# A change to a kernel

A Trainium2 kernel in raw Bass. Each change is traced through the code before it is run; then its result is given, and at the end why.

## The inputs

From the reference program:

~~~python
D_MODEL = 1024
BATCH = 1
SEQ = 256
DEPTH = 1
POOL_WINDOWS = (2, 4, 8, 16)
POOL_GROUPS = len(POOL_WINDOWS)
POOL_GROUP_W = 128
POOL_W = POOL_GROUPS * POOL_GROUP_W
GDN_HEADS = 8
GDN_DK = 128
GDN_DV = 128
GDN_W = GDN_HEADS * GDN_DK
GDN_CONV = 4
GDN_CHUNK = 64
N_BRANCH = 2
IN_SPLITS = (POOL_W,
             POOL_W + 3 * GDN_W,
             POOL_W + 4 * GDN_W,
             POOL_W + 4 * GDN_W + GDN_HEADS,
             POOL_W + 4 * GDN_W + 2 * GDN_HEADS)
IN_W = POOL_W + 4 * GDN_W + 2 * GDN_HEADS + N_BRANCH * D_MODEL
N_EXPERTS = 32
TOP_K = 4
EXPERT_HIDDEN = D_MODEL
SWIGLU_LIMIT = 7.0
SWIGLU_ALPHA = 1.702
MOE_BLOCK = 128
RMS_EPS = 1e-6
ADA_INIT_SCALE = 0.5
kernel_name = "hybrid_pool_gdn_moe_adaln"
_drawn_inputs = setup_inputs
def setup_inputs(seed: int = 0) -> dict:
    key = jax.random.key(seed)
    ks = jax.random.split(key, 26)
    L, D = DEPTH, D_MODEL
    nrm = lambda k, shape: jax.random.normal(k, shape, jnp.float32)
    fan = lambda k, shape, fan_in: nrm(k, shape) * fan_in ** -0.5
    dt = jnp.exp(jax.random.uniform(ks[11], (L, GDN_HEADS), jnp.float32,
                                    minval=math.log(1e-3), maxval=math.log(1e-1)))
    return {
        "x": nrm(ks[0], (BATCH, SEQ, D)),
        "c": nrm(ks[1], (BATCH, D)),
        "ada_w": fan(ks[2], (L, D, 6 * D), D) * ADA_INIT_SCALE,
        "ada_b": 0.01 * nrm(ks[3], (L, 6 * D)),
        "norm_mix_g": 1.0 + 0.05 * nrm(ks[4], (L, D)),
        "norm_ffn_g": 1.0 + 0.05 * nrm(ks[5], (L, D)),
        "w_in": fan(ks[6], (L, D, IN_W), D),
        "conv_w": fan(ks[7], (L, GDN_CONV, 3 * GDN_W), GDN_CONV),
        "pool_w": fan(ks[8], (L, POOL_GROUPS, POOL_GROUP_W, POOL_GROUP_W), POOL_GROUP_W),
        "pool_scale": 1.0 + 0.05 * nrm(ks[9], (L, POOL_W)),
        "a_log": jnp.log(jax.random.uniform(ks[10], (L, GDN_HEADS), jnp.float32, minval=1.0, maxval=16.0)),
        "dt_bias": dt + jnp.log(-jnp.expm1(-dt)),
        "gdn_norm_g": 1.0 + 0.05 * nrm(ks[12], (L, GDN_DV)),
        "w_pool_out": fan(ks[13], (L, POOL_W, D), POOL_W),
        "w_gdn_out": fan(ks[14], (L, GDN_W, D), GDN_W),
        "w_out": fan(ks[15], (L, D, D), D),
        "router_w": fan(ks[16], (L, D, N_EXPERTS), D),
        "router_b": 0.01 * nrm(ks[17], (L, N_EXPERTS)),
        "exp_w1": fan(ks[18], (L, N_EXPERTS, D, 2 * EXPERT_HIDDEN), D),
        "exp_b1": 0.01 * nrm(ks[19], (L, N_EXPERTS, 2 * EXPERT_HIDDEN)),
        "exp_w2": fan(ks[20], (L, N_EXPERTS, EXPERT_HIDDEN, D), EXPERT_HIDDEN),
        "exp_b2": 0.01 * nrm(ks[21], (L, N_EXPERTS, D)),
        "final_norm_g": 1.0 + 0.05 * nrm(ks[22], (D,)),
    }
def setup_inputs(seed=0):
    import zlib
    import numpy as np
    out = dict(_drawn_inputs(seed))
    spreads = {}
    factors = {'ada_b': 3.364,
     'norm_mix_g': 3.447,
     'pool_scale': 5.152,
     'a_log': 3.572,
     'gdn_norm_g': 7.455,
     'router_b': 49.232,
     'exp_b1': 64.0,
     'exp_b2': 64.0,
     'norm_ffn_g': 8.0}
    for name, (base, spread) in spreads.items():
        noise = np.random.default_rng([zlib.crc32(name.encode()), seed]).standard_normal(out[name].shape)
        drawn = base * np.exp(spread * noise) if base else spread * noise
        out[name] = __import__('jax').numpy.asarray(drawn.astype(out[name].dtype))
    for name, factor in factors.items():
        out[name] = (out[name] * factor).astype(out[name].dtype)
    return out
~~~

## The kernel

This version passes the check below. Parts that the changes do not touch are left out, as marked.

~~~python
from contextlib import ExitStack
import numpy as np
import concourse.bass as bass
from concourse import mybir
F32 = mybir.dt.float32
I32 = mybir.dt.int32
U32 = mybir.dt.uint32
ALU = mybir.AluOpType
ACT = mybir.ActivationFunctionType
AX = mybir.AxisListType
P = 128
D = 1024
S = 256
T = S // P
KC = D // P
HEADS = 8
# ... lines 17 to 20 left out
WINDOWS = (2, 4, 8, 16)
POOL_W = 512
GDN_W = 1024
TAPS = 4
E = 32
TOPK = 4
SLOTS = 64
MAX_BLOCKS = E + TOPK * S // SLOTS
RING = 6
CW = 512
EPS = 1e-6
LIMIT = 7.0
ALPHA = 1.702
COL_POOL = 0
COL_QKV = POOL_W
COL_Z = COL_QKV + 3 * GDN_W
COL_BA = COL_Z + GDN_W
COL_GATE = COL_BA + 2 * HEADS
ROW_C = 0
ROW_ADA_B = 8
ROW_G1 = 56
ROW_G2 = 64
ROW_POOL = 72
ROW_GDN = 76
ROWS = 77
CONST = {}
_at = 0
# ... lines 48 to 54 stand in the diff
def constants():
    c = np.zeros((P, CONST_W), np.float32)
    r, q = np.meshgrid(np.arange(P), np.arange(P), indexing="ij")
    near = (r // HALF == q // HALF) & (r <= q)
    def put(name, a):
        o, w = CONST[name]
        c[:, o:o + w] = a
    put("ident", r == q)
    put("ones", 1.0)
    put("causal", r <= q)
    put("near", near)
    put("cross", np.where(q < HALF, -1.0 * ((r > q) & (r < HALF)), 1.0 * near))
    put("strict", r > q)
    put("before", r < q)
    for s in LEVELS:
        off = (r // (2 * s) == q // (2 * s)) & (q // s % 2 == 1) & (r // s % 2 == 0)
        put(f"off{s}T", off)
    put("octs", r // OCT == q // OCT)
    put("lane", r[:, :OCT] % OCT == q[:, :OCT])
    put("iota", np.arange(S + 1))
# ... lines 75 to 80 stand in the diff
    put("count", np.concatenate([1.0 / np.minimum(t + 1, w) for w in WINDOWS]))
    return c
def program(nc, x, c, ada_w, ada_b, norm_mix_g, norm_ffn_g, w_in, conv_w, pool_w, pool_scale, a_log,
            dt_bias, gdn_norm_g, w_pool_out, w_gdn_out, w_out, router_w, router_b, exp_w1, exp_b1,
            exp_w2, exp_b2, final_norm_g, const, out):
    with ExitStack() as ctx:
        ctx.enter_context(nc.allow_non_contiguous_dma(reason="small parameter rows"))
        def sb(name, shape, dt=F32):
            return ctx.enter_context(nc.sbuf_tensor(name, shape, dt))
        def sem(name):
            return ctx.enter_context(nc.semaphore(name))
        ring = sb("ring", [P, RING, KC, CW])
        consts = sb("consts", [P, CONST_W])
        region_x = sb("region_x", [P, 2048])
        region_h = sb("region_h", [P, 2048])
        qkv = sb("qkv", [P, 24, S])
        region_y = sb("region_y", [P, KC, S])
        region_z = sb("region_z", [P, HEADS, S])
        work = sb("work", [P, 9728])
        cols = sb("cols", [P, ROWS])
        conv_cols = sb("conv_cols", [P, TAPS, 24])
        mod = sb("mod", [P, 48])
        scale1 = sb("scale1", [P, KC])
        scale2 = sb("scale2", [P, KC])
        c_act = sb("c_act", [P, KC])
        rw = sb("rw", [P, KC, E])
        rb = sb("rb", [P, E])
        stat = sb("stat", [P, 2, 4])
        heads_in = sb("heads_in", [P, 12, T, HEADS])
        top = sb("top", [P, T, 8])
        top_i = sb("top_i", [P, T, 8], U32)
        small = sb("small", [P, 48])
        blocks_i = sb("blocks_i", [1, 2 * P + E], I32)
        def const_tile(name):
            o, w = CONST[name]
            return consts[:, o:o + w]
        ident = const_tile("ident")
        ones = const_tile("ones")
        def over_heads(tile):
            return tile.unsqueeze(1).to_broadcast([P, HG, P])
        def per_head(a):
            return a.unsqueeze(2).to_broadcast([P, HG, P])
        xt = region_x[:, :].rearrange("p (t d) -> p t d", t=T)
        hT = region_h[:, :].rearrange("p (c s) -> p c s", c=KC)
        q_of, k_of, v_of = (qkv[:, i * HEADS:(i + 1) * HEADS, :] for i in range(3))
        BETA, APLUS, MAG, EMAG, ONEP, LN1P, G, GC, GCX, EG, KDF, BEG = range(12)
        sq = work[:, 0:4096].rearrange("p (i n) -> p i n", i=8)
        norms = work[:, 0:S]
        u_pool = work[:, 4096:5120].rearrange("p (g s) -> p g s", g=4)
        pool_a = work[:, 5120:6144].rearrange("p (g s) -> p g s", g=4)
        pool_b = work[:, 6144:7168].rearrange("p (g s) -> p g s", g=4)
        y_pool = work[:, 7168:8192].rearrange("p (g s) -> p g s", g=4)
        pw = work[:, 8192:8704].rearrange("p (g n) -> p g n", g=4)
# ... lines 134 to 139 stand in the diff
            return tensor[:, i * 1024:(i + 1) * 1024].rearrange("p (t h n) -> p t h n", t=T, h=HG)
        decay = matrices(region_x, 0)
        decayT = matrices(region_x, 1)
        lT, inv, invT, prod, off, eg_row, vb, kbg, kdec = (matrices(work, i) for i in range(9))
        oct_of = prod[:, 0].rearrange("p h n -> p (h n)").rearrange("p (t h i j) -> p t h i j", t=T, h=HG, i=OCT)
        oct_tiles = prod[:, 1].rearrange("p h n -> p (h n)")
        oct_l = oct_tiles[:, 0:64].rearrange("p (t h j) -> p t h j", t=T, h=HG)
        oct_inv = oct_tiles[:, 64:128].rearrange("p (t h j) -> p t h j", t=T, h=HG)
        oct_all = oct_tiles[:, 64:128].rearrange("p (b j) -> p b j", j=OCT)
        oct_step = oct_tiles[:, 128:192].rearrange("p (b j) -> p b j", j=OCT)
        state = work[:, 9216:9728].rearrange("p (h n) -> p h n", h=HG)
        o_nat = qkv[:, 16:24, :].rearrange("p (g a) s -> p g (a s)", g=2) \
            .rearrange("p g (t h n) -> p g t h n", t=T, h=HG)
        o_flat = qkv[:, 16:24, :].rearrange("p (b a) s -> p b (a s)", b=4)
        o_sq = work[:, 0:2048].rearrange("p (b n) -> p b n", b=4)
        gate1 = k_of
        xn2 = k_of.rearrange("p h s -> p (h s)").rearrange("p (t d) -> p t d", t=T)
        x1T = hT
        mixed = k_of.rearrange("p (n a) s -> p n (a s)", n=4)
        scale_row, shift_row = (q_of[:, 4 * i:4 * i + 4, :].rearrange("p a s -> p (a s)") for i in range(2))
        gt1_row = work[:, 5120:6144]
        h2 = v_of.rearrange("p h s -> p (h s)").rearrange("p (t d) -> p t d", t=T)
        m = 0
        def take(n, parts=P):
            nonlocal m
            a = work[0:parts, m:m + n]
            m += n
# ... lines 167 to 188 left out
        blocks_row = b8[0:E, 768:896]
# ... lines 190 to 192 left out
        counts_e = b8[0:E, 964:966]
# ... lines 194 to 200 left out
        bank = [ctx.enter_context(nc.psum_tensor(f"bank{i}", [P, 512], F32)) for i in range(8)]
# ... lines 202 to 209 left out
        c_in = sem("c_in")
        tables_in = sem("tables_in")
        x_in = sem("x_in")
        early_in = sem("early_in")
        b_in = sem("b_in")
        fin_in = sem("fin_in")
        out_done = sem("out_done")
        landed = [sem(f"landed{i}") for i in range(RING)]
        used = [sem(f"used{i}") for i in range(RING)]
        vec_chain = sem("vec_chain")
        pe_c = sem("pe_c")
        act_adarow = sem("act_adarow")
        pe_adacol = sem("pe_adacol")
        pe_rows = sem("pe_rows")
        vec_cols = sem("vec_cols")
        vec_eps = sem("vec_eps")
        act_c = sem("act_c")
        act_xsq = sem("act_xsq")
        vec_xn = sem("vec_xn")
        pe_xT = sem("pe_xT")
        vec_adastep = sem("vec_adastep")
        vec_ada = sem("vec_ada")
        pe_ada = sem("pe_ada")
        vec_hT = sem("vec_hT")
        pe_pair = sem("pe_pair")
        vec_pair = sem("vec_pair")
# ... lines 236 to 241 stand in the diff
        vec_pooled = sem("vec_pooled")
        pe_ypool = sem("pe_ypool")
        vec_ypool = sem("vec_ypool")
        pool_sq = sem("pool_sq")
        pe_ssq = sem("pe_ssq")
        act_norm = sem("act_norm")
        vec_rnorm = sem("vec_rnorm")
        pe_norm = sem("pe_norm")
        vec_norm = sem("vec_norm")
        vec_g = sem("vec_g")
        vec_beg = sem("vec_beg")
        pe_g = sem("pe_g")
        vec_diag = sem("vec_diag")
        pe_grow = sem("pe_grow")
        pe_kk = sem("pe_kk")
        vec_darg = sem("vec_darg")
        act_decay = sem("act_decay")
        pool_decay = sem("pool_decay")
        vec_l = sem("vec_l")
        pe_nat = sem("pe_nat")
        act_nat2 = sem("act_nat2")
        pe_lT = sem("pe_lT")
        vec_lT = sem("vec_lT")
        pool_off = sem("pool_off")
        vec_inv = sem("vec_inv")
        vec_oct = sem("vec_oct")
# ... lines 268 to 344 left out
        def cut(w, lo, n=CW):
            return w[0, :, lo:lo + n].rearrange("(c p) n -> p c n", p=P)
# ... lines 347 to 350 left out
        for i in range(6):
            chunks += [("qkv", cut(w_in, COL_QKV + CW * i)), ("ada2", cut(ada_w, CW * (4 + i)))]
        chunks += [("ada2", cut(ada_w, CW * 10)), ("pool", cut(w_in, COL_POOL)), ("ada2", cut(ada_w, CW * 11))]
        chunks += [("gate0", cut(w_in, COL_GATE + CW * i)) for i in range(2)]
        chunks += [("pool_out", w_pool_out[0].rearrange("(c p) n -> p c n", p=P))]
        chunks += [("z", cut(w_in, COL_Z + CW * i)) for i in range(2)]
        chunks += [("gate1", cut(w_in, COL_GATE + D + CW * i)) for i in range(2)]
        chunks += [("gdn_out", cut(w_gdn_out, CW * i)) for i in range(2)]
        chunks += [("w_out", cut(w_out, CW * i)) for i in range(2)]
# ... lines 360 to 370 left out
        def further_blocks(eng, body):
            eng.wait_ge(vec_route, 1)
            count = eng.value_load(blocks_i[0:1, 2 * P + E - 1:2 * P + E], min_val=E, max_val=MAX_BLOCKS)
            with eng.Fori(1, count) as n:
                body(n)
            return count
# ... lines 377 to 379 left out
        def expert_of(eng, n):
            return eng.value_load(blocks_i[0:1, bass.ds(n, 1)], min_val=0, max_val=E - 1)
        def first_block_of(eng, e):
            return eng.value_load(blocks_i[0:1, bass.ds(e + (2 * P - 1), 1)], min_val=1, max_val=MAX_BLOCKS - 1)
        def start_of(eng, n):
            return eng.value_load(blocks_i[0:1, bass.ds(n + P, 1)], min_val=0, max_val=S - SLOTS)
        @block.sync
        def _(sp):
# ... lines 388 to 391 left out
            for n, (kind, src) in enumerate(chunks):
                if n >= RING:
                    sp.wait_ge(used[n % RING], n // RING)
                dst = ring[:, n % RING, :, :]
                if kind in parts_of:
                    dst = slot_as(n % RING, parts_of[kind])
                sp.dma_start(dst, src).then_inc(landed[n % RING], 16)
                if n == RING - 1:
                    sp.dma_start(consts[:, 2 * P:CONST_W], const[:, 2 * P:CONST_W]).then_inc(tables_in, 16)
            def stream(e, blocks_before):
                for s in range(RING):
                    src = w1_dram[e, :, 2 * s:2 * s + 2, :] if s < 4 else w2_dram[e, s - 4]
                    sp.wait_ge(used[s], blocks_before + USES)
                    sp.dma_start(slot_as(s, 2), src).then_inc(landed[s], 16)
            stream(0, 0)
            sp.wait_ge(vec_x1, 4)
            for i in range(2):
                at = slice(i * SLOTS, i * SLOTS + E)
                sp.dma_start(b1_rows[at, :], exp_b1[0][:, i * D:(i + 1) * D]).then_inc(b_in, 16)
                sp.dma_start(b2_rows[at, :], exp_b2[0][:, i * 512:(i + 1) * 512]).then_inc(b_in, 16)
            sp.dma_start(fin_g, final_norm_g.partition_broadcast(P)).then_inc(fin_in, 16)
            sp.wait_ge(vec_route, 1)
            with sp.Fori(1, E) as e:
                stream(e, first_block_of(sp, e))
            for t in range(T):
                sp.wait_ge(vec_out, t + 1)
                sp.dma_start(out[0, t * P:(t + 1) * P, :], fin[:, t, :]).then_inc(out_done, 16)
            sp.wait_ge(out_done, 16 * T)
        @block.gpsimd
        def _(pool):
            pool.wait_ge(vec_hT, 1)
            pool.dma_start(pw, pool_w[0].rearrange("g p n -> p g n")).then_inc(early_in, 16)
            pool.dma_start(wba, cut(w_in, COL_BA, 2 * HEADS)).then_inc(early_in, 16)
            pool.dma_start(small[:, 0:8], dt_bias[0].partition_broadcast(P)).then_inc(early_in, 16)
            pool.dma_start(small[:, 8:16], a_log[0].partition_broadcast(P)).then_inc(early_in, 16)
            pool.dma_start(rb[:, :], router_b[0].partition_broadcast(P)).then_inc(early_in, 16)
            pool.dma_start(rw[:, :, :], router_w[0].rearrange("(c p) n -> p c n", p=P)).then_inc(early_in, 16)
            for i in range(8):
                pool.wait_ge(act_silu, i + 1)
                src = qkv[:, 2 * i:2 * i + 2, :].rearrange("p a s -> p (a s)")
                nc.gpsimd.tensor_tensor(sq[:, i, :], src, src, ALU.mult).then_inc(pool_sq, 1)
            for g in range(2):
                for t in range(T):
                    b = 2 * g + t
                    pool.wait_ge(act_decay, b + 1)
                    nc.gpsimd.tensor_tensor(decay[:, t], decay[:, t], over_heads(const_tile("strict")), ALU.mult)
                    nc.gpsimd.tensor_tensor(decayT[:, t], decayT[:, t], over_heads(const_tile("causal")),
                                            ALU.mult).then_inc(pool_decay, 1)
                for t in range(T):
                    pool.wait_ge(vec_l, 2 * g + t + 1)
                    nc.gpsimd.tensor_tensor(inv[:, t], decay[:, t], over_heads(const_tile("octs")),
                                            ALU.mult).then_inc(pool_off, 1)
                for i, s in enumerate(LEVELS):
                    for t in range(T):
                        if i:
                            pool.wait_ge(pe_prod, 8 * g + 2 * (i - 1) + t + 1)
                        else:
                            pool.wait_ge(vec_lT, 2 * g + t + 1)
                        nc.gpsimd.tensor_tensor(off[:, t], lT[:, t], over_heads(const_tile(f"off{s}T")),
                                                ALU.mult).then_inc(pool_off, 1)
            pool.wait_ge(vec_w, 2)
            for b in range(4):
                pool.wait_ge(vec_o, b + 1)
                nc.gpsimd.tensor_tensor(o_sq[:, b, :], o_flat[:, b, :], o_flat[:, b, :], ALU.mult).then_inc(pool_osq, 1)
            pool.wait_ge(act_spread, 4)
            pool.wait_ge(vec_h2, 1)
            nc.gpsimd.tensor_tensor(h2[:, 0, :], h2[:, 0, :], shift_row, ALU.add).then_inc(pool_h2, 1)
        @block.scalar
        def _(act):
            act.dma_start(rows[ROW_ADA_B:ROW_ADA_B + 48, :],
                          ada_b.rearrange("l (r n) -> (l r) n", n=P)).then_inc(rows_in, 16)
            for j in range(TAPS):
                act.dma_start(conv_rows[24 * j:24 * j + 24, :],
                              conv_w[0, j, :].rearrange("(r n) -> r n", n=P)).then_inc(rows_in, 16)
            for row, src, n in ((ROW_G1, norm_mix_g, 8), (ROW_G2, norm_ffn_g, 8), (ROW_POOL, pool_scale, 4),
                                (ROW_GDN, gdn_norm_g, 1)):
                act.dma_start(rows[row:row + n, :], src.rearrange("l (r n) -> (l r) n", n=P)).then_inc(rows_in, 16)
            act.wait_ge(pe_c, 1)
            nc.scalar.activation(c_act[:, :], bank[7][:, 0:8], ACT.Silu).then_inc(act_c, 1)
            act.wait_ge(x_in, 16 * T)
            for t in range(T):
                nc.scalar.activation(region_y[:, 4 * t:4 * t + 4, :].rearrange("p c s -> p (c s)"), xt[:, t, :],
                                     ACT.Square, accum_out=stat[:, 0, t:t + 1]).then_inc(act_xsq, 1)
            act.wait_ge(act_xsq, 2)
            act.wait_ge(vec_eps, 1)
            nc.scalar.activation(stat[:, 0, 2:4], stat[:, 0, 0:2], ACT.Sqrt, scale=1.0 / D,
                                 bias=small[:, 16:17]).then_inc(act_xsq, 1)
# ... lines 479 to 484 stand in the diff
            act.wait_ge(pe_ba, 1)
            act.wait_ge(vec_ba, 1)
            nc.scalar.activation(heads_in[:, BETA], bank[4][:, 0:32].rearrange("p (t n) -> p t n", t=T)[:, :, 0:8],
                                 ACT.Sigmoid).then_inc(act_ba, 1)
            for i in range(4):
                if i == 2:
                    act.wait_ge(vec_ba, 2)
                    nc.scalar.activation(heads_in[:, EMAG], heads_in[:, MAG], ACT.Exp, scale=-1.0)
                    nc.scalar.activation(small[:, 24:32], small[:, 8:16], ACT.Exp).then_inc(act_ba, 1)
                act.wait_ge(pe_pair, 14 + i + 1)
                nc.scalar.activation(region_y[:, 2 * i:2 * i + 2, :], pair((14 + i) % 4),
                                     ACT.Sigmoid).then_inc(act_pair, 1)
            act.wait_ge(pe_ssq, 1)
            nc.scalar.activation(norms, bank[4][:, 0:S], ACT.Sqrt, scale=const_tile("qscale"),
                                 bias=small[:, 17:18]).then_inc(act_norm, 1)
            act.wait_ge(vec_g, 2)
            nc.scalar.activation(heads_in[:, EG:KDF + 1], heads_in[:, EG:KDF + 1], ACT.Exp).then_inc(act_ba, 1)
            def z_copy(i):
                act.wait_ge(pe_z, i + 1)
                nc.scalar.activation(region_z[:, 2 * i:2 * i + 2, :], pair(7), ACT.Silu).then_inc(act_z, 1)
            def gate1_copy(i):
                act.wait_ge(pe_gate1, i + 1)
                nc.scalar.activation(gate1[:, 2 * i:2 * i + 2, :], pair(6 + i % 2), ACT.Sigmoid).then_inc(act_gate1, 1)
            for g in range(2):
                for t in range(T):
                    b = 2 * g + t
# ... lines 511 to 514 left out
                def gt1_copy(i):
                    act.wait_ge(pe_spread, i + 2)
                    nc.scalar.activation(gt1_row[:, i * 512:(i + 1) * 512], bank[6][:, :],
                                         ACT.Copy).then_inc(act_gt1, 1)
# ... lines 519 to 522 left out
                for t in range(T):
                    act.wait_ge(pe_nat, 2 * g + t + 1)
                    for out_, b, what in ((kbg if t else kdec, 3 * t + 1, BEG if t else KDF), (vb, 3 * t + 2, BETA)):
                        for h in range(HG):
                            ins = nc.scalar.activation(out_[:, t, h], quad(b)[:, h], ACT.Copy,
# ... lines 528 to 531 left out
                for t in range(T):
                    act.wait_ge(pe_invT, 2 * g + t + 1)
                    nc.scalar.activation(invT[:, t], quad(3 * t + 2), ACT.Copy).then_inc(act_invT, 1)
                for i, s in enumerate(LEVELS):
                    for t in range(T):
                        act.wait_ge(pe_prod, 8 * g + 2 * i + t + 1)
                        if s < HALF:
                            ins = nc.scalar.activation(prod[:, t], quad(3 * t + 1), ACT.Copy)
                        else:
                            ins = nc.scalar.activation(prod[HALF:P, t, :, 0:HALF], quad(3 * t + 1)[HALF:P, :, 0:HALF],
                                                       ACT.Copy)
                        ins.then_inc(act_prod, 1)
                for t in range(T):
                    act.wait_ge(pe_uw, 2 * g + t + 1)
                    nc.scalar.activation(vb[:, t], quad(3 * t), ACT.Copy).then_inc(act_u, 1)
# ... lines 547 to 550 left out
                for h in range(HG):
                    ins = nc.scalar.activation(o_nat[:, g, 1, h], quad(3)[:, h], ACT.Copy,
# ... lines 553 to 564 left out
            for i, row in enumerate((scale_row, shift_row)):
                act.wait_ge(pe_spread, i + 4)
                for h in range(2):
                    at = slice(h * SLOTS, (h + 1) * SLOTS)
                    nc.scalar.activation(row.rearrange("q (c p) -> q p c", c=KC)[:, at, :],
                                         bank[4 + 2 * i + h][:, :].rearrange("q (p c) -> q p c", c=KC),
                                         ACT.Copy).then_inc(act_spread, 1)
# ... lines 572 to 575 left out
            def copy_x1T(n):
                act.wait_ge(pe_x1T, n + 1)
                nc.scalar.activation(x1T[:, 4 * (n % 2):4 * (n % 2) + 4, (n // 2) * P:(n // 2 + 1) * P],
                                     bank[n][:, :].rearrange("p (f s) -> p f s", f=4), ACT.Copy).then_inc(act_x1T, 1)
# ... lines 580 to 594 left out
            nc.scalar.activation(gt2_row, bank[6][:, :], ACT.Copy).then_inc(act_gt2, 1)
            act.wait_ge(vec_logits, 2)
            nc.scalar.activation(expw[:, :, 0:4], expw[:, :, 0:4], ACT.Exp).then_inc(act_top, 1)
            def gathered(m):
                act.wait_ge(pe_gather, m + 1)
                at_least(act, pe_xturn, m)
                nc.scalar.activation(x_nat, bank[3][:, :], ACT.Copy).then_inc(act_xnat, 1)
            def turned_x(m):
                act.wait_ge(pe_xturn, m + 1)
                nc.scalar.activation(xT.rearrange("p c a s -> p (c a s)"), bank[3][:, :], ACT.Copy).then_inc(act_xT, 1)
            def turned_act(n, b):
                act.wait_ge(pe_actT, 2 * n + b + 1)
                nc.scalar.activation(actT[:, b].rearrange("p c a s -> p (c a s)"), bank[b][:, 0:256],
                                     ACT.Copy).then_inc(act_actT, 1)
            def serve(n):
# ... lines 610 to 615 left out
                nc.scalar.activation(wselT, bank[2][:, 0:T * P], ACT.Copy).then_inc(act_selT, 1)
# ... lines 617 to 633 left out
        def _(pe):
# ... lines 635 to 642 left out
            def project(out_ap, n, j, rhs, kc=KC, w=None, each=None):
# ... lines 644 to 651 left out
            def ada_rows(q):
                arrived(q)
                w = slot_as(q % RING, 2)
                for i in range(2):
                    for j in range(4):
                        mm = nc.tensor.matmul(bank[5][32 * j:32 * j + 32, :],
                                              c_act[:, 2 * q + i:2 * q + i + 1].to_broadcast([P, 32]),
# ... lines 659 to 667 left out
            for f in range(KC):
# ... lines 669 to 688 left out
                    if j == 0:
                        mm.then_inc(used[slot], 1)
                mm.then_inc(pe_ada, 1)
            released = {}
            for i in range(12):
                released[i] = (vec_conv, i + 1)
            for i in range(2):
                released[12 + i] = (vec_pair, i + 1)
            for i in range(4):
                released[14 + i] = (act_pair, i + 1)
            def pair_of(i, n, j, rhs, kc=KC, w=None):
                if i >= 4:
                    pe.wait_ge(*released[i - 4])
                elif i:
                    pe.wait_ge(vec_hT, KC)
                for a in range(2):
                    mm = project(pair(i % 4)[:, a, :], n, j + a, rhs, kc, w and (lambda k, a=a: w(k, a)),
                                 vec_hT if i + a == 0 else None)
                mm.then_inc(pe_pair, 1)
                return mm
            def ada2_columns(m):
                ada_columns(m, bank[7][:, 4 * m:4 * m + 4])
            for i in range(12):
                n = chunk_no["qkv"][i // 2]
                arrived(n)
                pair_of(i, n, 2 * (i % 2), hT)
                if i % 2:
                    free_slot(n)
# ... lines 717 to 730 stand in the diff
                n = chunk_no["gate0"][i // 2]
                arrived(n)
                pair_of(14 + i, n, 2 * (i % 2), hT)
                if i % 2:
                    free_slot(n)
                    ada2_columns(6 + i // 2)
            pe.wait_ge(vec_g, 1)
            for i, rates in enumerate(("near", "cross", "causal", "strict")):
                mm = nc.tensor.matmul(bank[6][:, 16 * i:16 * i + 16], const_tile(rates),
                                      heads_in[:, G].rearrange("p t h -> p (t h)"), start=True, stop=True)
            mm.then_inc(pe_g, 1)
            pe.wait_ge(vec_pooled, 1)
            pe.wait_ge(act_ba, 1)
            for i in range(2):
                for a in range(2):
                    mm = nc.tensor.matmul(pair(4 + i)[:, a, :], pw[:, 2 * i + a, :], pool_b[:, 2 * i + a, :],
                                          start=True, stop=True)
            mm.then_inc(pe_ypool, 1)
            pe.wait_ge(vec_ypool, 1)
            pick = const_tile("pick")
            for r in range(4):
                pe.wait_ge(pool_sq, 2 * r + 2)
                for j in range(4):
                    mm = nc.tensor.matmul(bank[4][32 * j:32 * j + 32, 0:S], pick[:, 31 - r:63 - r],
                                          sq[:, 2 * r + j // 2, (j % 2) * S:(j % 2 + 1) * S],
                                          start=(r == 0), stop=(r == 3))
# ... lines 757 to 765 left out
            for r in range(4):
                if r:
                    pe.wait_ge(vec_norm, 4 * r)
                for j in range(4):
                    at = slice(32 * j, 32 * j + 32)
                    mm = nc.tensor.matmul(bank[4 + j][:, 0:S],
                                          ident[at, 32 * j + r:32 * j + r + 1].to_broadcast([32, P]), norms[at, :],
# ... lines 773 to 777 left out
            def z_tile(i, a, lo=0, hi=KC):
# ... lines 779 to 783 left out
                for k in range(lo, hi):
                    mm = nc.tensor.matmul(pair(7)[:, a, :], w_slot(n, j, k), hT[:, k, :],
                                          start=(k == 0), stop=(k == KC - 1))
                if a and hi == KC:
# ... lines 788 to 790 left out
            def gate1_pair(i):
# ... lines 792 to 799 left out
                for a in range(2):
                    mm = project(pair(6 + i % 2)[:, a, :], n, 2 * (i % 2) + a, hT)
# ... lines 802 to 804 left out
            def spread(cols_, half, b):
                for j in range(4):
                    f = 4 * half + j
                    mm = nc.tensor.matmul(bank[b][:, j * P:(j + 1) * P], cols_[:, f:f + 1].to_broadcast([P, P]), ident,
# ... lines 809 to 811 left out
            for g in range(2):
# ... lines 813 to 840 left out
                else:
                    for k in range(KC):
                        mm = nc.tensor.matmul(bank[6][:, 0:E], mod[:, 24 + k:25 + k].to_broadcast([P, P]), rw[:, k, :],
                                              start=(k == 0), stop=(k == KC - 1))
# ... lines 845 to 858 left out
                nc.tensor.matmul(bank[0][:, :], const_tile("octs"), prod[:, 0].rearrange("p h n -> p (h n)"),
# ... lines 860 to 945 left out
            for h in range(HEADS):
# ... lines 947 to 961 left out
            def mix_out(n, lo=0, hi=KC):
                t, h = n // 2, n % 2
                for k in range(lo, hi):
                    mm = nc.tensor.matmul(bank[4 + n][:, :], region_y[:, k, t * P:(t + 1) * P],
                                          ring[:, chunk_no["w_out"][h] % RING, k, :],
                                          start=(k == 0), stop=(k == KC - 1))
                    if n == 0 and k == 0:
                        carry(mm)
                if hi == KC:
# ... lines 971 to 980 left out
            def score(t):
                for k in range(KC):
                    mm = nc.tensor.matmul(bank[4 + t][:, 0:E], x1T[:, k, t * P:(t + 1) * P], rw[:, k, :],
                                          start=(k == 0), stop=(k == KC - 1))
# ... lines 985 to 999 left out
            mix_out(3, 4, KC)
            free_slot(chunk_no["w_out"][1])
            for j in range(4):
                for h in range(2):
                    f = 4 * h + j
                    mm = nc.tensor.matmul(bank[6][h * SLOTS:(h + 1) * SLOTS, j * P:(j + 1) * P],
                                          mod[:, 40 + f:41 + f].to_broadcast([P, SLOTS]), ident, start=True, stop=True)
# ... lines 1007 to 1014 left out
            for t in range(T):
                mm = nc.tensor.matmul(bank[5][:, t * E:(t + 1) * E], const_tile("before"), mask[:, t, :],
                                      start=True, stop=(t == 0))
                if t:
                    mm = nc.tensor.matmul(bank[5][:, t * E:(t + 1) * E], ones, mask[:, 0, :], start=False, stop=True)
            mm.then_inc(pe_route, 1)
            pe.wait_ge(act_gt2, 1)
            for t in range(T):
                mm = nc.tensor.matmul(bank[6][0:E, 0:1], mask[:, t, :], ones[:, 0:1], start=(t == 0), stop=(t == 1))
# ... lines 1024 to 1042 left out
            def bias(n):
                pe.wait_ge(act_xT, n + 1)
                pe.wait_ge(vec_onehot, n + 1)
                for h in range(2):
                    for b in range(2):
                        nc.tensor.matmul(bank[b][h * SLOTS:(h + 1) * SLOTS, :], onehot[b * SLOTS:b * SLOTS + E, :],
                                         b1_rows[b * SLOTS:b * SLOTS + E, h * 512:(h + 1) * 512],
                                         start=True, stop=False)
            def hidden(n, q, i, b):
                c = 2 * q + i
                for h in range(2):
                    lo = b * D + h * 512
                    mm = nc.tensor.matmul(bank[b][h * SLOTS:(h + 1) * SLOTS, :], xT[:, c % 4, c // 4, :],
                                          slot_as(q, 2)[:, i, lo:lo + 512], start=False, stop=(c == KC - 1))
# ... lines 1057 to 1092 left out
            def biases_out():
                pe.wait_ge(vec_route, 1)
                pe.wait_ge(vec_b2, 2)
                for t in range(T):
                    for h in range(2):
                        at = slice(h * SLOTS, h * SLOTS + E)
# ... lines 1099 to 1125 left out
            nc.tensor.matmul(bank[6][:, 32:32 + E], blocks_row, const_tile("causal")[0:E, 0:E],
# ... lines 1127 to 1145 left out
            count = further_blocks(pe, serve)
            combine(count - 1, last=True)
        @block.vector
        def _(dve):
# ... lines 1150 to 1166 left out
            def ada_sums(n, place):
# ... lines 1168 to 1171 left out
                for k in range(KC):
                    half = ada_sum[:, n % 2, k % 2, :]
                    if k > 1:
                        dve.wait_ge(vec_adastep, KC * n + k - 1)
# ... lines 1176 to 1179 left out
                dve.wait_ge(vec_adastep, KC * n + KC)
# ... lines 1181 to 1184 left out
                    bank[4][:, 0:16].rearrange("p (i j) -> p i j", i=4),
                    cols[:, ROW_ADA_B:ROW_ADA_B + 16].rearrange("p (j i) -> p i j", j=4), ALU.add))
            link(stt(scale1[:, :], mod[:, 8:16], 1.0, cols[:, ROW_G1:ROW_G1 + 8], ALU.add, ALU.mult))
            dve.wait_ge(pe_xT, 1)
            for f in range(KC):
                ins = ts(hT[:, f, :], turned(f), scale1[:, f:f + 1], mod[:, f:f + 1], ALU.mult, ALU.add)
                ins.then_inc(vec_hT, 1)
            for i in range(12):
                dve.wait_ge(pe_pair, i + 1)
                src = pair(i % 4)
                for j in range(TAPS - 1, -1, -1):
                    shift = TAPS - 1 - j
                    steps = []
                    for a in range(2):
                        f = 2 * i + a
                        w = conv_cols[:, j, f:f + 1]
                        if shift == 0:
                            steps.append(ts(qkv[:, f, :], src[:, a, :], w, None, ALU.mult))
                        else:
                            steps.append(stt(qkv[:, f, shift:S], src[:, a, 0:S - shift], w, qkv[:, f, shift:S],
                                             ALU.mult, ALU.add))
                    if j:
                        link(*steps)
                    else:
                        steps[1].then_inc(vec_conv, 1)
                if i % 2:
                    ada_sums(i // 2, chunk_no["ada2"][i // 2])
            for m in (6, 7):
                ada_sums(m, chunk_no["ada2"][m])
            dve.wait_ge(pe_ba, 1)
            dve.wait_ge(early_in, 16 * 6)
            tt(heads_in[:, APLUS], bank[4][:, 0:32].rearrange("p (t n) -> p t n", t=T)[:, :, 8:16],
               small[:, 0:8].unsqueeze(1).to_broadcast([P, T, HEADS]), ALU.add).then_inc(vec_ba, 1)
            dve.wait_ge(vec_ba, 1)
            stt(heads_in[:, MAG], heads_in[:, APLUS], -1.0, heads_in[:, APLUS], ALU.mult, ALU.max).then_inc(vec_ba, 1)
            for i in range(2):
                dve.wait_ge(pe_pair, 12 + i + 1)
                copy(u_pool[:, 2 * i:2 * i + 2, :], pair(i)).then_inc(vec_pair, 1)
            dve.wait_ge(vec_pair, 2)
            src, held = u_pool, (pool_a, pool_b)
            for i in range(4):
                dst, w = held[i % 2], 2 ** i
                link(tt(dst[:, i:4, w:S], src[:, i:4, w:S], src[:, i:4, 0:S - w], ALU.add),
                     copy(dst[:, i:4, 0:w], src[:, i:4, 0:w]))
                src = dst
            counts = const_tile("count").rearrange("p (g n) -> p g n", g=4)
            dve.wait_ge(tables_in, 16)
            ts(small[:, 17:18], const_tile("qscale"), EPS, None, ALU.mult)
            for i, w in enumerate(WINDOWS):
                src = held[i % 2]
                link(tt(pool_b[:, i, 0:16], src[:, i, 0:16], counts[:, i, :], ALU.mult),
                     stt(pool_b[:, i, 16:S], src[:, i, 16:S], 1.0 / w, u_pool[:, i, 16:S], ALU.mult, ALU.subtract))
            tt(pool_b[:, :, 0:16], pool_b[:, :, 0:16], u_pool[:, :, 0:16], ALU.subtract).then_inc(vec_pooled, 1)
            dve.wait_ge(act_ba, 2)
            u, denom, z, z2, acc = (heads_in[:, what] for what in (EMAG, ONEP, LN1P, MAG, KDF))
            link(ts(denom, u, 2.0, None, ALU.add))
            link(recip(denom, denom), ts(heads_in[:, APLUS], heads_in[:, APLUS], 0.0, None, ALU.max))
            link(tt(z, u, denom, ALU.mult))
            link(tt(z2, z, z, ALU.mult))
            link(ts(acc, z2, 1.0 / 17, None, ALU.mult))
# ... lines 1245 to 1248 left out
            stt(heads_in[:, G], heads_in[:, LN1P], -1.0, small[:, 24:32].unsqueeze(1).to_broadcast([P, T, HEADS]),
# ... lines 1250 to 1267 left out
            for r in range(4):
                dve.wait_ge(pe_norm, r + 1)
                for j in range(4):
                    a = qkv[:, 4 * r + j, :]
                    tt(a, a, bank[4 + j][:, 0:S], ALU.mult).then_inc(vec_norm, 1)
# ... lines 1273 to 1288 left out
            for g in range(2):
# ... lines 1290 to 1294 left out
                for t in range(T):
                    for part, at, what in ((lo, lo, GC), (lo, hi, GCX), (hi, hi, GC)):
                        ins = tt(prod[part, t, :, at], ident[part, part].unsqueeze(1).to_broadcast([HALF, HG, HALF]),
                                 heads_in[part, what, t, HG * g:HG * g + HG].unsqueeze(2)
                                 .to_broadcast([HALF, HG, HALF]), ALU.mult)
# ... lines 1300 to 1317 left out
                lane = const_tile("lane")
                octs = const_tile("octs").rearrange("p (b j) -> p b j", j=OCT)
                link(copy(oct_all, lane.unsqueeze(1).to_broadcast([P, 2 * HG, OCT])))
# ... lines 1321 to 1326 left out
                for t in range(T):
                    ins = tt(oct_of[:, t], oct_l[:, t].unsqueeze(2).to_broadcast([P, HG, OCT, OCT]),
                             lane.unsqueeze(1).unsqueeze(3).to_broadcast([P, HG, OCT, OCT]), ALU.mult)
# ... lines 1330 to 1332 left out
                for k in range(OCT - 1, 0, -1):
                    link(tt(oct_step[:, :, 0:k], oct_all[:, :, k:k + 1].to_broadcast([P, 2 * HG, k]),
                            rows_of[:, :, k, 0:k], ALU.mult))
                    link(tt(oct_all[:, :, 0:k], oct_all[:, :, 0:k], oct_step[:, :, 0:k], ALU.subtract))
                for t in range(T):
                    tt(inv[:, t].rearrange("p h (b j) -> p h b j", j=OCT),
                       oct_inv[:, t].unsqueeze(2).to_broadcast([P, HG, P // OCT, OCT]),
                       octs.unsqueeze(1).to_broadcast([P, HG, P // OCT, OCT]), ALU.mult).then_inc(vec_inv, 1)
                if g == 0:
                    dve.wait_ge(pe_spread, 1)
                    tt(rb[:, :], rb[:, :], bank[6][:, 0:E], ALU.add)
                    for k in range(KC):
# ... lines 1345 to 1401 left out
            def scale_tokens(t):
# ... lines 1403 to 1405 left out
                stt(h2[:, t, :].rearrange("q (c p) -> q c p", c=KC), xt[:, t, :].rearrange("q (p c) -> q c p", c=KC),
                    small[:, 22 + t:23 + t], scale_row.rearrange("q (c p) -> q c p", c=KC),
                    ALU.mult, ALU.mult).then_inc(vec_h2, 1)
            lanes = const_tile("iota")[:, 0:E]
            def choose(t):
                dve.wait_ge(pe_logits, t + 1)
                link(stt(logits[:, t, :], bank[4 + t][:, 0:E], small[:, 22 + t:23 + t], rb[:, :], ALU.mult, ALU.add))
# ... lines 1413 to 1415 left out
                link(tt(each4[:, t], lanes.unsqueeze(1).to_broadcast([P, TOPK, E]),
                        idx[:, t, 0:TOPK].unsqueeze(2).to_broadcast([P, TOPK, E]), ALU.is_equal))
# ... lines 1418 to 1435 left out
            slots = const_tile("iota")[:, 1:S + 1]
# ... lines 1437 to 1441 left out
            def mark(e):
                ts(onehot, ones[:, 0:SLOTS], const_tile("expert")[:, bass.ds(e, 1)], None, ALU.mult)\
# ... lines 1444 to 1446 left out
            link(stt(slot_of, bank[5][:, 0:2 * E].rearrange("p (t e) -> p t e", t=T), 1.0, mask, ALU.add, ALU.mult))
# ... lines 1448 to 1450 left out
            link(ts(counts_e[:, 0:1], bank[6][0:E, 0:1], float(SLOTS), 1.0, ALU.is_gt, ALU.add))
            for k in range(2, -(-S // SLOTS)):
                link(ts(counts_e[:, 1:2], bank[6][0:E, 0:1], float(SLOTS * k), None, ALU.is_gt))
                link(tt(counts_e[:, 0:1], counts_e[:, 0:1], counts_e[:, 1:2], ALU.add))
            ts(blocks_row, ones[0:E, :], counts_e[:, 0:1], None, ALU.mult).then_inc(vec_blocks, 1)
            dve.wait_ge(pe_route, 3)
            row = const_tile("row")
            link(ts(upto, bank[6][:, 32:32 + E], row, None, ALU.is_le))
            link(tt(ends, bank[6][:, 32:32 + E], upto, ALU.mult))
            link(nc.vector.tensor_reduce(block_cols[:, 0:1], upto, AX.X, ALU.add),
                 nc.vector.tensor_reduce(block_cols[:, 2:3], ends, AX.X, ALU.max))
            link(ts(block_cols[:, 0:1], block_cols[:, 0:1], float(E - 1), None, ALU.min),
                 tt(block_cols[:, 1:2], row, block_cols[:, 2:3], ALU.subtract))
            ts(block_cols[:, 1:2], block_cols[:, 1:2], float(SLOTS), float(S - SLOTS), ALU.mult, ALU.min)\
# ... lines 1465 to 1468 left out
            link(tt(expw[:, :, 0:4], expw[:, :, 0:4], expw[:, :, 4:5].to_broadcast([P, T, 4]), ALU.mult))
            link(*(tt(each4[:, t], each4[:, t], expw[:, t, 0:TOPK].unsqueeze(2).to_broadcast([P, TOPK, E]), ALU.mult)
# ... lines 1471 to 1474 left out
            copy(gatew_twice[:, :, 0:E], gatew)
            copy(gatew_twice[:, :, SLOTS:SLOTS + E], gatew).then_inc(vec_gatew, 1)
            dve.wait_ge(pe_route, 4)
            copy(blocks_i[:, 2 * P:2 * P + E], bank[6][0:1, 32:32 + E])
# ... lines 1479 to 1481 left out
            for h in range(2):
                at = slice(h * SLOTS, h * SLOTS + E)
# ... lines 1484 to 1486 left out
            copy(gatewT, bank[2][:, 0:S]).then_inc(vec_b2, 1)
# ... lines 1488 to 1499 left out
            def serve(n):
# ... lines 1501 to 1503 left out
                for t in range(T):
                    ins = ts(wsel[:, t], slots[:, bass.ds(start, SLOTS)].unsqueeze(1).to_broadcast([P, 2, SLOTS]),
# ... lines 1506 to 1538 left out
_INS = ["x", "c", "ada_w", "ada_b", "norm_mix_g", "norm_ffn_g", "w_in", "conv_w", "pool_w", "pool_scale", "a_log",
        "dt_bias", "gdn_norm_g", "w_pool_out", "w_gdn_out", "w_out", "router_w", "router_b", "exp_w1", "exp_b1",
        "exp_w2", "exp_b2", "final_norm_g"]
_OUT = (1, S, D)
# ... lines 1543 to 1559 left out
~~~

## The check

Each version is built for the chip and then run in the instruction-level simulator with its race detector on. The run must end, and the outputs must be finite and agree with the reference within bounds. A version can fail by a data race, a semaphore race, a deadlock, NaN or inf, wrong values, a read of memory that it has not written, or a refusal by the build. The simulator fills memory that was never written with NaN and refuses most reads of bytes that still belong to an earlier tile.

## Change 1, to the kernel above

~~~diff
--- before.py
+++ after.py
@@ -48,7 +48,7 @@
 for _name, _w in (("ident", P), ("ones", P), ("causal", P), ("near", P), ("cross", P), ("strict", P), ("before", P),
                   ("octs", P), ("lane", OCT), ("off8T", P), ("off16T", P),
                   ("off32T", P), ("off64T", P), ("iota", S + 1), ("row", 1),
-                  ("pick", 63), ("qscale", 1), ("count", len(WINDOWS) * 16), ("expert", E)):
+                  ("pick", 63), ("qscale", 1), ("count", len(WINDOWS) * 16), ("expert", E), ("sixteen", 2 * HEADS)):
     CONST[_name] = (_at, _w)
     _at += _w
 CONST_W = _at
@@ -75,6 +75,7 @@
     e = np.arange(E)[None, :]
     put("expert", (r[:, :E] % SLOTS == e) & (r[:, :E] % SLOTS < E))
     put("row", np.arange(P)[:, None])
+    put("sixteen", r[:, :16] % 32 == q[:, :16])
     put("pick", np.arange(63) == 31)
     put("qscale", np.where(np.arange(P) % 32 < HEADS // 4, P, 1)[:, None])
     t = np.arange(16)
@@ -134,6 +135,7 @@
         wba = work[:, 8704:8832].rearrange("p (c n) -> p c n", c=KC)
         rows = work[:, 8832:8960]
         conv_rows = work[:, 8960:9088]
+        ba_strips = work[:, 8832:9088]
         ada_row = qkv[:, 22:24, :].rearrange("p a s -> p (a s)")
         ada_sum = region_z[:, :, :].rearrange("p (b a h) s -> p b a (h s)", b=2, a=2)
         def matrices(tensor, i):
@@ -236,6 +238,8 @@
         act_pair = sem("act_pair")
         vec_conv = sem("vec_conv")
         act_silu = sem("act_silu")
+        pe_bastrips = sem("pe_bastrips")
+        act_bastrips = sem("act_bastrips")
         pe_ba = sem("pe_ba")
         vec_ba = sem("vec_ba")
         act_ba = sem("act_ba")
@@ -479,6 +483,9 @@
             act.wait_ge(used[3], 1)
             nc.scalar.activation(ada_row, bank[5][:, :], ACT.Copy).then_inc(act_adarow, 1)
             for i in range(12):
+                if i == 11:
+                    act.wait_ge(pe_bastrips, 1)
+                    nc.scalar.activation(ba_strips, bank[5][:, 0:S], ACT.Copy).then_inc(act_bastrips, 1)
                 act.wait_ge(vec_conv, i + 1)
                 a = qkv[:, 2 * i:2 * i + 2, :]
                 nc.scalar.activation(a, a, ACT.Silu).then_inc(act_silu, 1)
@@ -717,14 +724,22 @@
                 if i % 2 and i > 1:
                     ada2_columns(i // 2 - 1)
             pe.wait_ge(early_in, 16 * 6)
-            for t in range(T):
-                for k in range(KC):
-                    mm = nc.tensor.matmul(bank[4][:, t * 16:(t + 1) * 16], hT[:, k, t * P:(t + 1) * P], wba[:, k, :],
-                                          start=(k == 0), stop=(k == KC - 1))
-            mm.then_inc(pe_ba, 1)
+            pe.wait_ge(tables_in, 16)
+            for r in range(2):
+                for j in range(4):
+                    k = 4 * r + j
+                    mm = nc.tensor.matmul(bank[5][32 * j:32 * j + 32, 0:S],
+                                          wba[:, k, :].unsqueeze(1).to_broadcast([P, 2, 2 * HEADS]), hT[:, k, :],
+                                          start=(r == 0), stop=(r == 1))
+            mm.then_inc(pe_bastrips, 1)
             arrived(chunk_no["pool"][0])
             for i in range(2):
                 pair_of(12 + i, chunk_no["pool"][0], 2 * i, hT)
+            pe.wait_ge(act_bastrips, 1)
+            for t in range(T):
+                mm = nc.tensor.matmul(bank[4][:, t * 16:(t + 1) * 16], ba_strips[:, t * P:(t + 1) * P],
+                                      const_tile("sixteen"), start=True, stop=True)
+            mm.then_inc(pe_ba, 1)
             free_slot(chunk_no["pool"][0])
             ada2_columns(5)
             for i in range(4):
~~~

### Trace

1. Hunks in order.
   - The `CONST` list gains `("sixteen", 2 * HEADS)`, 16 columns at the end of `consts`.
   - `constants()` fills it with `r[:, :16] % 32 == q[:, :16]`.
   - `ba_strips = work[:, 8832:9088]` is a new view over `rows` and `conv_rows`.
   - Semaphores `pe_bastrips` and `act_bastrips` are new.
   - ACT, before silu 11, waits `pe_bastrips` 1, copies `bank[5][:, 0:S]` to `ba_strips` and increments `act_bastrips`.
   - PE drops 16 matmuls into bank 4. It adds a wait on `tables_in`, 8 strip matmuls into bank 5, and, after pairs 12 and 13, a wait on `act_bastrips` and 2 matmuls into bank 4 that carry `pe_ba`.

2. Constant and space. `r[:, :16]` and `q[:, :16]` are both [128,16], and the slot is 16 wide, so the assignment fits. Columns before the change: 7·128 + 128 + 8 + 4·128 + 257 + 1 + 63 + 1 + 64 + 32 = 1962 (taking OCT as 8, from `oct_l` with 64 columns = T·HG·OCT and the name off8T). Now it is 1978, or 7912 bytes. Printed tensors: ring 98304, consts 7912, region_x and region_h 16384, qkv 24576, region_y and region_z 16384, work 38912, cols 308, conv_cols 384, mod 192, the three KC tiles 96, rw 1024, rb 128, stat 32, heads_in 768, top and top_i 128, small 192, blocks_i 1152. The total is 206876 of about 212,800, leaving about 5,900 bytes. The growth of 64 bytes fits.

3. Who writes "sixteen" before PE reads it? It lies beyond column 2P, so the sync DMA `consts[:, 2 * P:CONST_W]` brings it, with `tables_in` 16. PE now has `pe.wait_ge(tables_in, 16)` before any use. That is the only printed DMA on `tables_in`, and 16 is its full count. SP issues it after chunk n=5, which needs no `used` wait, so the wait is satisfiable. The host array comes from `c = np.zeros((P, CONST_W))`, which grows with it.

4. Arithmetic of the strips. r=0, j=0: k=0 to partitions 0:32 with start. r=0, j=3: k=3 to 96:128. r=1, j=0: k=4 to 0:32 with stop. r=1, j=3: k=7. Strip j therefore holds the contraction over k=j and k=j+4. The stationary operand repeats 16 weights twice, so row 32j+m holds output m%16. The second matmul gives out[token, n] = sum over p of strips[p, token]·(p%32==n), picking rows n, 32+n, 64+n, 96+n for n<16. Rows 16..31 of each strip meet zero. All eight k slices are summed once each. Are the zero-weighted rows finite? They are written copies of real sums, since all 32 rows of each quadrant are outputs, so yes. The result at `bank[4][:, t*16:(t+1)*16]` has the old layout, tokens on partitions.

5. Do four open accumulation groups in bank 5 clear each other's bits? The Trainium skill (PSUM) puts the `first_mm` clearing at bank × written 32-partition quadrants. Each j owns one quadrant, with M=32 exactly, so the r=0 start of j=1 leaves j=0 alone. In bank 4 the t=1 start clears bits but not data, and t=0 is already complete.

6. Is the stationary operand legal? `wba[:, k, :].unsqueeze(1).to_broadcast([P, 2, 2 * HEADS])` has dim 0 of 128 partitions, then [0,2],[1,16], which is 32 columns. Partitions come from dim 0, and the later steps stay inside the row. The skill's SBUF page describes operands as one start address with step and count pairs in a 4-D tensor layout, so a zero step followed by a unit step is expressible. Printed code already uses a zero-step stationary operand, `c_act[...].to_broadcast([P, 32])`, but in 2-D. Whether the builder insists on a 2-D `lhsT` is shown by no printed line; the element count 32 agrees with the output's 32 partitions. A small doubt remains here.

7. Bank 5 before the strips. Its printed users are `ada_rows` on PE and the ACT copy `nc.scalar.activation(ada_row, bank[5][:, :], ACT.Copy).then_inc(act_adarow, 1)`. That ada row is turned into columns by PE, the first ada columns feed `mod` and `scale1`, and `vec_hT` is produced only after that. PE waited `vec_hT` KC at pair i=1, so the ACT read of bank 5 precedes. If `turned(f)` used bank 5 (its definition is left out), the same `vec_hT` wait covers its reads by DVE.

8. Bank 5 after the strips. Pairs 12 and 13 use banks 0 and 1 (i%4), `ada2_columns(5)` bank 7, pairs 14..17 banks 2, 3, 0, 1, and `pe_g` bank 6. The next bank 5 writer is `pair(4 + i)` at i=1 for ypool. PE has by then waited `act_bastrips` 1, incremented by the read itself. No collision.

9. Bank 4. Its earlier reader, the DVE add over `bank[4][:, 0:16]`, precedes hT. Its readers after `pe_ba` are ACT's Sigmoid and DVE's APLUS. ypool's write to bank 4 still waits `act_ba` 1 and `vec_pooled`, both after those reads.

10. Bytes of `ba_strips`. `rows` and `conv_rows` are filled by DMAs and consumed by PE to make `cols` and `conv_cols`. ACT writes only after `pe_bastrips`, carried by a matmul after those reads, and matmuls complete in program order. `wba` ends at 8832, so there is no overlap with the operand or its DMA. The later tenant is `kdec` = matrices(work, 8), 8192:9216. ACT writes it after `pe_nat`, which PE raises after the two matmuls reading `ba_strips`. `y_pool` ends at 8192 and `pw` at 8704. `state` starts at 9216.

11. The ACT neighbour. Does the copy alter what silu 11 expects? It touches neither `qkv` nor `vec_conv`; `act_silu` still counts 1..12. ACT to PE is ordered through `act_bastrips`, one increment and one wait value, with no second incrementer.

12. Deadlock. ACT at i=11 has done silu 0..10, needing `vec_conv` 11. PE reaches the strips after pair 11, which waits `released[7]` = (`vec_conv`, 8); nothing printed there waits for silu. `early_in` 96 is six DMAs from Pool after `vec_hT` 1, issued before Pool's `act_silu` waits. PE pairs 12 and 13 wait `vec_conv` 9 and 10. Then PE waits ACT, which needs only `vec_conv` 11 and `pe_bastrips`. DVE's conv 11 (i=10) needs `pe_pair` 11, already given.

13. A less direct cycle: `ada_sum` has two buffers (`n % 2`), so `ada_sums(7)` may wait for `ada2_columns(5)`, now behind the ACT wait. DVE has by then finished all 12 convs, so ACT is not held by it. PE passes `act_bastrips`, issues `pe_ba`, then the columns. DVE waits `pe_ba` only after `ada_sums(7)`. No loop closes. Ring slots: the pool slot is freed two short matmuls later, after pairs that precede the ACT wait, and the PE wait depends on no chunk later than the pool one. The body of `free_slot` is left out, but it stays directly ahead of `ada2_columns(5)`.

14. Precision: all of it is fp32 with a different sum order, and the copy by ACT is fp32 to fp32. The difference in beta and decay is rounding only.

15. Forecast: no fault follows from the printed lines. The riskiest new access is ACT's write of `ba_strips` over `rows`/`conv_rows` together with its bank 5 read, closed by `act.wait_ge(pe_bastrips, 1)` and `pe.wait_ge(act_bastrips, 1)`. The remaining doubt is the builder's view of the 3-D stationary operand. The version should pass.

Verdict before the run: it passes the check (chance of passing: 87 in 100).

### Result

The version was refused by the build.

~~~text
AssertionError: matmul: the stationary operand (lhsT) lowers to [[9728, 128], [0, 2], [1, 16]], which must be a [K, M] pattern with exactly one free dimension (got 3 dims including the partition dim); slice or rearrange lhsT so its free dims merge (the compiler back end: "RHS AP can only have one free dimension")
  line 1572, in kernel: program(nc, *args)
  line 640, in program: @block.tensor
  line 731, in _: mm = nc.tensor.matmul(bank[5][32 * j:32 * j + 32, 0:S],
~~~

## Trying a fix

The build refuses the stationary operand at line 731: `[[9728, 128], [0, 2], [1, 16]]` has two free dimensions and only one is allowed. `unsqueeze(1).to_broadcast([P, 2, 2 * HEADS])` makes them, and steps 0 and 1 cannot merge. Step 6 of the trace left this open as a small doubt. This repair takes 32 columns in one run, so that all 32 rows of each strip are written; 16 columns would leave old rows for the copy. The run of 32 that ends with slice k holds its weights last. For k = 0 it begins in `pw`, loaded under the same `early_in`. Extending forward would reach `rows` at k = 7. `sixteen` must then pick rows 16 to 31. The second new matmul's stationary operand is already one run.

~~~diff
--- before.py
+++ after.py
@@ -76,5 +76,5 @@
     put("expert", (r[:, :E] % SLOTS == e) & (r[:, :E] % SLOTS < E))
     put("row", np.arange(P)[:, None])
-    put("sixteen", r[:, :16] % 32 == q[:, :16])
+    put("sixteen", r[:, :16] % 32 == q[:, :16] + 16)
     put("pick", np.arange(63) == 31)
     put("qscale", np.where(np.arange(P) % 32 < HEADS // 4, P, 1)[:, None])
@@ -137,4 +137,5 @@
         conv_rows = work[:, 8960:9088]
         ba_strips = work[:, 8832:9088]
+        ba_runs = work[:, 8688:8832]
         ada_row = qkv[:, 22:24, :].rearrange("p a s -> p (a s)")
         ada_sum = region_z[:, :, :].rearrange("p (b a h) s -> p b a (h s)", b=2, a=2)
@@ -730,5 +731,5 @@
                     k = 4 * r + j
                     mm = nc.tensor.matmul(bank[5][32 * j:32 * j + 32, 0:S],
-                                          wba[:, k, :].unsqueeze(1).to_broadcast([P, 2, 2 * HEADS]), hT[:, k, :],
+                                          ba_runs[:, 16 * k:16 * k + 32], hT[:, k, :],
                                           start=(r == 0), stop=(r == 1))
             mm.then_inc(pe_bastrips, 1)
~~~

Each stationary operand is now [128, 32] with one unit-step free dimension. Strip rows 16 to 31 hold the wanted sums; rows 0 to 15 hold finite products that meet zeros in `sixteen`. The new read of the last 16 columns of `pw` follows the `early_in` wait, and the next printed writer there comes after `pe_nat`. No allocation or count changes. What remains is a fault that the build refusal hid, in the reuse of bank 5 or in left-out lines. Chance of passing: 86 in 100.

The patched version passed the check.

The run confirms that the build accepts the run of 32 columns and that the outputs hold with `sixteen` picking the upper half; the patched version was not run on a chip. The patch cures the fault for the check and adds no wait. The strips keep their shape. It gives up independence of layout: for k = 0 the operand borrows 16 columns of `pw`, so the 16 columns directly before `wba` must be written and finite by then.

## Why change 1 failed

The rule is the builder's: outside DoubleRow, everything after the partition dimension of a stationary operand has to merge into one step and count. The message gives it and quotes the compiler back end. A block repeated with step 0 restarts its addresses, so it cannot merge. Before the change `wba[:, k, :]` was the moving operand and the stationary one was `hT[:, k, t * P:(t + 1) * P]`, a single run.

On a chip. The build refuses this version, so no program exists and nothing reaches a chip.

The trace in hindsight. Step 6 went wrong. It wrote out the right pattern, "[0,2],[1,16], which is 32 columns", and then tested it against the general 4-D operand description on the SBUF page, taking legality for engine operands in general as legality for `lhsT`. It saw that `c_act[...].to_broadcast([P, 32])` is 2-D and kept a small doubt, yet set a matching element count against that doubt. The count says nothing about whether the two free dimensions merge.

The printed stationary operands, such as `pick[:, 31 - r:63 - r]`, `const_tile(rates)` and `ident[at, ...].to_broadcast([32, P])`, each have one free dimension. The TensorE page describes LDWEIGHTS by a column count and, for FWL, by a single column step. Those were hints. Step 15 named the doubt but ranked the `ba_strips` ordering above it.

Step 13 says `ada_sums(7)` may wait for `ada2_columns(5)`; the lines that would show such a wait are left out, so this is unconfirmed. Of the orderings that the trace argued for, the passing run of the patched version bears out steps 7 to 10 and 12 as far as the check reaches. Step 10 shows less than it says: the printed ACT loop writes `kdec` only for `t` = 0, columns 8192:8704, which do not touch `ba_strips`. No printed line writes the other half of `kdec`, 8704:9216.

To carry over. When a change gives a matmul a new stationary operand, write its lowered step and count pairs and, outside DoubleRow, check that everything after the partition dimension merges into one; a zero-step repeat of a block wider than one column does not.
